# Residual-scale constant of a two-layer hybrid attention / short-convolution step with post-norm residuals

A Trainium2 kernel in Tile, reviewed for correctness before it was run.

## The reference

~~~python
import math
import jax, jax.numpy as jnp
from jax import lax
import numpy as np
D_MODEL = 1024
BATCH = 1
SEQ = 128
DEPTH = 2
DEC_BATCH = 1
DEC_SEQ = 512
PAST_LEN = 128
GRID_W = 64
N_HEADS_A = 4
HEAD_DIM_A = 64
V_DIM_A = 2 * HEAD_DIM_A
QK_WIDTH = N_HEADS_A * 2 * HEAD_DIM_A
WIDTH_A = N_HEADS_A * V_DIM_A
N_GROUPS_B = 4
CHUNK = 128
GROUP_DIM_B = 128
WIDTH_B = N_GROUPS_B * GROUP_DIM_B
IN_WIDTH_0 = 2 * QK_WIDTH + WIDTH_A + 2 * WIDTH_B
MIX_WIDTH_0 = WIDTH_A + WIDTH_B
WIDTH_C = D_MODEL
CONV_W = 3
D_FF = 4 * D_MODEL
ROPE_BASE = 10000.0
ROPE_PAIRS = HEAD_DIM_A // 4
LN_EPS = 1e-5
Q_BLOCK = 128
ALPHA = (2 * DEPTH) ** 0.25
BETA = (8 * DEPTH) ** -0.25
LAMBDA_INIT_0 = 0.8 - 0.6 * math.exp(-0.3 * 0)
kernel_name = 'hybrid_diffattn_sgu_shortconv_deepnorm_step'
def layer_norm(x, g, b):
    xf = x.astype(jnp.float32)
    mu = jnp.mean(xf, -1, keepdims=True)
    var = jnp.mean(jnp.square(xf - mu), -1, keepdims=True)
    return ((xf - mu) * lax.rsqrt(var + LN_EPS)).astype(x.dtype) * g + b
def layer_norm_plain(x):
    xf = x.astype(jnp.float32)
    mu = jnp.mean(xf, -1, keepdims=True)
    var = jnp.mean(jnp.square(xf - mu), -1, keepdims=True)
    return ((xf - mu) * lax.rsqrt(var + LN_EPS)).astype(x.dtype)
def rms_norm(x, g):
    xf = x.astype(jnp.float32)
    return (xf * lax.rsqrt(jnp.mean(jnp.square(xf), -1, keepdims=True) + LN_EPS)).astype(x.dtype) * g
def adaln(cvec, w_mod, b_mod):
    m = jax.nn.silu(cvec) @ w_mod + b_mod
    return [t[:, None, :] for t in jnp.split(m, 6, axis=-1)]
def grid_angles(n):
    rows = n // GRID_W
    row = jnp.repeat(jnp.arange(rows, dtype=jnp.float32), GRID_W)
    col = jnp.tile(jnp.arange(GRID_W, dtype=jnp.float32), rows)
    inv = 1.0 / (ROPE_BASE ** (jnp.arange(ROPE_PAIRS, dtype=jnp.float32) / ROPE_PAIRS))
    return row[:, None] * inv, col[:, None] * inv
def rotate(x, ang):
    cos = jnp.cos(ang)[:, None, None, :].astype(x.dtype)
    sin = jnp.sin(ang)[:, None, None, :].astype(x.dtype)
    x1, x2 = jnp.split(x, 2, axis=-1)
    return jnp.concatenate([x1 * cos - x2 * sin, x1 * sin + x2 * cos], axis=-1)
def axial_rope(x, ang_r, ang_c):
    half = HEAD_DIM_A // 2
    return jnp.concatenate([rotate(x[..., :half], ang_r), rotate(x[..., half:], ang_c)], axis=-1)
def diff_lambda(lq1, lk1, lq2, lk2, lambda_init):
    f = jnp.float32
    return (jnp.exp(jnp.sum(lq1.astype(f) * lk1.astype(f)))
            - jnp.exp(jnp.sum(lq2.astype(f) * lk2.astype(f))) + lambda_init)
def diff_attend(q, k, v, lam):
    s = jnp.einsum('bqhid,bkhid->bhiqk', q, k).astype(jnp.float32) * (HEAD_DIM_A ** -0.5)
    p = jax.nn.softmax(s, axis=-1)
    a = p[:, :, 0] - lam * p[:, :, 1]
    return jnp.einsum('bhqk,bkhv->bqhv', a.astype(v.dtype), v)
def blocked_diff_attend(q, k, v, lam):
    b, n = q.shape[:2]
    nb = n // Q_BLOCK
    qb = jnp.moveaxis(q.reshape(b, nb, Q_BLOCK, N_HEADS_A, 2, HEAD_DIM_A), 1, 0)
    ob = lax.map(lambda qi: diff_attend(qi, k, v, lam), qb)
    return jnp.moveaxis(ob, 0, 1).reshape(b, n, N_HEADS_A, V_DIM_A)
def ab_project(h, w_in):
    b, n, _ = h.shape
    q, k, v, u, g = jnp.split(h @ w_in, [QK_WIDTH, 2 * QK_WIDTH, 2 * QK_WIDTH + WIDTH_A,
                                         2 * QK_WIDTH + WIDTH_A + WIDTH_B], axis=-1)
    return (q.reshape(b, n, N_HEADS_A, 2, HEAD_DIM_A), k.reshape(b, n, N_HEADS_A, 2, HEAD_DIM_A),
            v.reshape(b, n, N_HEADS_A, V_DIM_A), u.reshape(b, n, N_GROUPS_B, GROUP_DIM_B),
            g.reshape(b, n, N_GROUPS_B, GROUP_DIM_B))
def chunk_sgu(u, v, sgu_w, sgu_b):
    b, n = u.shape[:2]
    vc = layer_norm_plain(v).reshape(b, n // CHUNK, CHUNK, N_GROUPS_B, GROUP_DIM_B)
    mixed = jnp.einsum('gpq,bcqgd->bcpgd', sgu_w, vc) + sgu_b.T[None, None, :, :, None]
    return u * mixed.reshape(b, n, N_GROUPS_B, GROUP_DIM_B)
def ab_output(attn, u, g, subln_g, sgu_w, sgu_b, w_out):
    b, n = attn.shape[:2]
    a = rms_norm(attn, subln_g) * (1.0 - LAMBDA_INIT_0)
    s = chunk_sgu(u, g, sgu_w, sgu_b)
    return jnp.concatenate([a.reshape(b, n, WIDTH_A), s.reshape(b, n, WIDTH_B)], axis=-1) @ w_out
def short_conv_mixer(h, w_in, conv_w, w_out):
    bg, cg, xt = jnp.split(h @ w_in, 3, axis=-1)
    z = cg * xt
    n = h.shape[1]
    pad = CONV_W // 2
    zp = jnp.pad(z, ((0, 0), (pad, pad), (0, 0)))
    y = zp[:, 0:n] * conv_w[0]
    for j in range(1, CONV_W):
        y = y + zp[:, j:j + n] * conv_w[j]
    return (bg * y) @ w_out
def sq_relu_mlp(h, w1, w2):
    return jnp.square(jax.nn.relu(h @ w1)) @ w2
def setup_inputs(seed: int = 0) -> dict:
    key = jax.random.key(seed)
    ks = iter(jax.random.split(key, 64))
    f = jnp.float32
    d = D_MODEL
    def nrm(shape, scale):
        return jax.random.normal(next(ks), shape, f) * scale
    return {
        'x_prompt': nrm((BATCH, SEQ, d), 1.0),
        'x_sample': nrm((DEC_BATCH, DEC_SEQ, d), 1.0),
        'cache_k0': nrm((DEC_BATCH, PAST_LEN, N_HEADS_A, 2, HEAD_DIM_A), 1.0),
        'cache_v0': nrm((DEC_BATCH, PAST_LEN, N_HEADS_A, V_DIM_A), 1.0),
        'c': nrm((DEC_BATCH, d), 1.0),
        'c_ctx': nrm((d,), 1.0),
        'w_mod0': nrm((d, 6 * d), d ** -0.5),
        'b_mod0': nrm((6 * d,), 0.02),
        'w_in0': nrm((d, IN_WIDTH_0), d ** -0.5),
        'lambda_q1_0': nrm((HEAD_DIM_A,), 0.1),
        'lambda_k1_0': nrm((HEAD_DIM_A,), 0.1),
        'lambda_q2_0': nrm((HEAD_DIM_A,), 0.1),
        'lambda_k2_0': nrm((HEAD_DIM_A,), 0.1),
        'subln_g0': 1.0 + nrm((V_DIM_A,), 0.02),
        'sgu_w0': nrm((N_GROUPS_B, CHUNK, CHUNK), CHUNK ** -0.5),
        'sgu_b0': 1.0 + nrm((N_GROUPS_B, CHUNK), 0.02),
        'w_out0': nrm((MIX_WIDTH_0, d), BETA * MIX_WIDTH_0 ** -0.5),
        'ln_mix_g0': 1.0 + nrm((d,), 0.02),
        'ln_mix_b0': nrm((d,), 0.02),
        'w_ff1_0': nrm((d, D_FF), d ** -0.5),
        'w_ff2_0': nrm((D_FF, d), BETA * D_FF ** -0.5),
        'ln_ff_g0': 1.0 + nrm((d,), 0.02),
        'ln_ff_b0': nrm((d,), 0.02),
        'w_mod1': nrm((d, 6 * d), d ** -0.5),
        'b_mod1': nrm((6 * d,), 0.02),
        'w_in1': nrm((d, 3 * WIDTH_C), d ** -0.5),
        'conv_w1': nrm((CONV_W, WIDTH_C), CONV_W ** -0.5),
        'w_out1': nrm((WIDTH_C, d), BETA * WIDTH_C ** -0.5),
        'ln_mix_g1': 1.0 + nrm((d,), 0.02),
        'ln_mix_b1': nrm((d,), 0.02),
        'w_ff1_1': nrm((d, D_FF), d ** -0.5),
        'w_ff2_1': nrm((D_FF, d), BETA * D_FF ** -0.5),
        'ln_ff_g1': 1.0 + nrm((d,), 0.02),
        'ln_ff_b1': nrm((d,), 0.02),
    }
def reference(x_prompt, x_sample, cache_k0, cache_v0, c, c_ctx,
              w_mod0, b_mod0, w_in0, lambda_q1_0, lambda_k1_0, lambda_q2_0, lambda_k2_0,
              subln_g0, sgu_w0, sgu_b0, w_out0, ln_mix_g0, ln_mix_b0, w_ff1_0, w_ff2_0,
              ln_ff_g0, ln_ff_b0,
              w_mod1, b_mod1, w_in1, conv_w1, w_out1, ln_mix_g1, ln_mix_b1, w_ff1_1, w_ff2_1,
              ln_ff_g1, ln_ff_b1):
    shared = ((w_mod0, b_mod0, ln_mix_g0, ln_mix_b0, w_ff1_0, w_ff2_0, ln_ff_g0, ln_ff_b0),
              (w_mod1, b_mod1, ln_mix_g1, ln_mix_b1, w_ff1_1, w_ff2_1, ln_ff_g1, ln_ff_b1))
    ang_r, ang_c = grid_angles(x_sample.shape[1])
    xp, xs = x_prompt, x_sample
    new_k0 = new_v0 = None
    for layer in range(DEPTH):
        w_mod, b_mod, g_mix, bt_mix, w_ff1, w_ff2, g_ff, bt_ff = shared[layer]
        sh_p, sc_p, ga_p, shf_p, scf_p, gaf_p = adaln(c_ctx[None, :], w_mod, b_mod)
        sh_s, sc_s, ga_s, shf_s, scf_s, gaf_s = adaln(c, w_mod, b_mod)
        hp = xp * (1.0 + sc_p) + sh_p
        hs = xs * (1.0 + sc_s) + sh_s
        if layer % 2 == 0:
            lam = diff_lambda(lambda_q1_0, lambda_k1_0, lambda_q2_0, lambda_k2_0, LAMBDA_INIT_0)
            qp, kp, vp, up, gp = ab_project(hp, w_in0)
            out_p = ab_output(diff_attend(qp, kp, vp, lam), up, gp, subln_g0, sgu_w0, sgu_b0, w_out0)
            new_k0, new_v0 = kp, vp
            qs, ks_, vs, us, gs = ab_project(hs, w_in0)
            qs = axial_rope(qs, ang_r, ang_c)
            k_all = jnp.concatenate([cache_k0, axial_rope(ks_, ang_r, ang_c)], axis=1)
            v_all = jnp.concatenate([cache_v0, vs], axis=1)
            out_s = ab_output(blocked_diff_attend(qs, k_all, v_all, lam), us, gs,
                              subln_g0, sgu_w0, sgu_b0, w_out0)
        else:
            out_p = short_conv_mixer(hp, w_in1, conv_w1, w_out1)
            out_s = short_conv_mixer(hs, w_in1, conv_w1, w_out1)
        xp = layer_norm(ALPHA * xp + ga_p * out_p, g_mix, bt_mix)
        xs = layer_norm(ALPHA * xs + ga_s * out_s, g_mix, bt_mix)
        fp = sq_relu_mlp(xp * (1.0 + scf_p) + shf_p, w_ff1, w_ff2)
        fs = sq_relu_mlp(xs * (1.0 + scf_s) + shf_s, w_ff1, w_ff2)
        xp = layer_norm(ALPHA * xp + gaf_p * fp, g_ff, bt_ff)
        xs = layer_norm(ALPHA * xs + gaf_s * fs, g_ff, bt_ff)
    return (xp, xs, new_k0, new_v0)
_drawn_inputs = setup_inputs
def setup_inputs(seed=0):
    import zlib
    import numpy as np
    out = dict(_drawn_inputs(seed))
    spreads = {}
    factors = {'cache_k0': 3.418,
     'cache_v0': 3.065,
     'lambda_q1_0': 28.324,
     'lambda_k1_0': 44.278,
     'lambda_q2_0': 3.991,
     'lambda_k2_0': 64.0,
     'subln_g0': 39.679,
     'sgu_b0': 26.508,
     'ln_mix_g1': 2.713,
     'ln_mix_b1': 2.922,
     'ln_ff_g1': 7.706,
     'ln_ff_b1': 7.812}
    for name, (base, spread) in spreads.items():
        noise = np.random.default_rng([zlib.crc32(name.encode()), seed]).standard_normal(out[name].shape)
        drawn = base * np.exp(spread * noise) if base else spread * noise
        out[name] = __import__('jax').numpy.asarray(drawn.astype(out[name].dtype))
    for name, factor in factors.items():
        out[name] = (out[name] * factor).astype(out[name].dtype)
    return out
~~~

## The kernel before

This version passed the check below.

Parts that the change does not touch are left out, as marked.

~~~python
from contextlib import ExitStack, nullcontext
import numpy as np
import concourse.bass as bass
import concourse.tile as tile
from concourse import mybir
F32 = mybir.dt.float32
F32R = mybir.dt.float32r
I32 = mybir.dt.int32
AF = mybir.ActivationFunctionType
ALU = mybir.AluOpType
AX = mybir.AxisListType
PSUM = bass.MemoryType.PSUM
P = 128
D = 1024
KT = D // P
NS = 512
NP = 128
T = NS + NP
HALF = 320
NH = 4
DEPTH = 2
ALPHA = (2 * DEPTH) ** 0.25
EPS = 1e-5
LAMBDA_INIT = 0.2
QK_SCALE = 0.125
SEGS = {0: [(0, HALF, 0)], 1: [(HALF, NS, 0), (NS, T, 1)]}
COLS = {0: (0, HALF), 1: (HALF, T)}
FULL = [(0, NS, 0), (NS, T, 1)]
LOOKAHEAD = 3
AHEAD = 36
WARM = (10, 18, 12)
ORDER = ("F a1 C0 V0 b1 a2 X0 F V1 b2 F a3 F F N0 C1 M0 b3 V2 a4 "
         "b4 V3 a5 b5 F F V4 X1 F F F F C2 a6 N1 F M1 V5 b6 X2 "
         "F V6 N2 a7 b7 F F C3 F M2 V7 X3 N3 M3").split()
def build(ctx, tc, io):
    nc = tc.nc
    V, S, G = nc.vector, nc.scalar, nc.gpsimd
    const = ctx.enter_context(tc.tile_pool(name="const", bufs=1))
    hp = ctx.enter_context(tc.tile_pool(name="hp", bufs=16))
    rawp = ctx.enter_context(tc.tile_pool(name="rawp", bufs=4))
    w1p = ctx.enter_context(tc.tile_pool(name="w1p", bufs=4))
    dramp = ctx.enter_context(tc.tile_pool(name="dramp", bufs=1, space=bass.MemoryType.DRAM))
    def split(hl, src):
        S.copy(out=hl[:, 0], in_=src)
        V.tensor_tensor(out=hl[:, 1], in0=src, in1=hl[:, 0].bitcast(F32), op=ALU.subtract)
    PASSES = ((0, 0), (0, 1), (1, 0))
    def mm3(ps, lhs, rhs, first, last):
        for n, (i, j) in enumerate(PASSES):
            nc.tensor.matmul(ps, lhs(i), rhs(j), start=first and n == 0, stop=last and n == 2)
    wpools = [w1p]
    stream = {"loaded": 0, "next": 0, "w": {}, "slot": 0}
    NSTRIP = io["wall"].shape[0]
    def raw_tile():
        return rawp.tile([P, D], F32, name="raw")
    def prepare(i):
        raw = raw_tile()
        stream["dma"] = nc.sync.dma_start(out=raw, in_=io["wall"][i])
        pool = wpools[stream["slot"] % len(wpools)]
        stream["slot"] += 1
        w = pool.tile([P, 2, D], F32R, name="w")
        split(w, raw)
        stream["w"][i] = w
    def prefetch(i):
        while stream["loaded"] <= min(i, NSTRIP - 1):
            prepare(stream["loaded"])
            stream["loaded"] += 1
    def strip(ahead=True, behind=None):
        i = stream["next"]
        stream["next"] += 1
        if ahead:
            prefetch(i + LOOKAHEAD)
        with nullcontext() if behind is None else tc.issue_after(behind.ins):
            step_background()
        return stream["w"].pop(i)
    def load(name, shape, src=None, pool=const, start=nc.sync.dma_start):
        t = pool.tile(shape, F32, name=name)
        start(out=t, in_=io[name] if src is None else src)
        return t
    start_dma = []
    def in_turn():
        return tc.issue_after(start_dma[-1].ins) if start_dma else nullcontext()
    def start_load(out, in_):
        with in_turn():
            start_dma.append(nc.sync.dma_start(out=out, in_=in_))
    cT = load("cT", [P, KT, 2], start=start_load)
    sel0 = load("sel0", [P, 2], start=start_load)
    bmod = [load("bmod0", [P, 48], start=start_load), None]
    mean_h = const.tile([P, P], F32, name="mean_h")
    G.memset(mean_h, 1.0 / P)
    mean_hr = const.tile([P, P], F32R, name="mean_hr")
    S.copy(out=mean_hr, in_=mean_h)
    mean_w = const.tile([P, P], F32, name="mean_w")
    G.memset(mean_w, 1.0 / D)
    eps_t = const.tile([P, 1], F32, name="eps_t")
    G.memset(eps_t, EPS)
    cs = const.tile([P, KT, 32], F32, name="cs")
    G.memset(cs, 0.0)
    silu = S.activation(out=cs[:, :, 0:2], in_=cT, func=AF.Silu)
    with tc.issue_after(silu.ins):
        S.preload_act_table_set("natural_log_exp_and_others")
    modT = [const.tile([P, 2, 6, KT], F32, name=f"modT{i}") for i in range(2)]
    def mod_finish(views):
        for out, in0, in1, scale in views:
            if scale:
                V.scalar_tensor_tensor(out=out, in0=in0, scalar=1.0, in1=in1, op0=ALU.add, op1=ALU.add)
            else:
                V.tensor_tensor(out=out, in0=in0, in1=in1, op=ALU.add)
    def mod_section(layer, sec, ps, rows):
        for k in range(0, KT, 2):
            raws = [raw_tile() for _ in range(2)]
            for n, raw in enumerate(raws):
                r0 = (k + n) * P
                nc.sync.dma_start(out=raw, in_=io[f"wmod{layer}"][r0:r0 + P, sec * D:(sec + 1) * D])
            first = None
            for j in (2, 3, 0, 1):
                b = j % 2
                with nullcontext() if first is None else tc.issue_after(first.ins):
                    ins = nc.tensor.matmul(ps[32 * j:32 * j + 32, :], cs[:, k + j // 2, :],
                                           raws[j // 2][:, b * 512:(b + 1) * 512], start=k == 0, stop=k == KT - 2)
                first = first or ins
            yield
        msb = rows()
        S.copy(out=msb, in_=ps)
        p2 = ps[:, 0:16].rearrange("p (f i) -> p f i", f=4)
        for f in range(4):
            nc.tensor.matmul(p2[:, f, :], msb[:, f * P:(f + 1) * P], sel, start=True, stop=True)
        pv = p2.rearrange("p f (b i) -> p b f i", b=2)
        mod_finish([(modT[layer][:, i, sec, :].rearrange("p (b f) -> p b f", b=2), pv[:, :, :, i],
                     bmod[layer][:, sec * KT:(sec + 1) * KT].rearrange("p (b f) -> p b f", b=2), sec in (1, 4))
                    for i in range(2)])
        yield
    def mod_products(layer, sec, rows):
        for f in range(KT):
            raw = raw_tile()
            nc.sync.dma_start(out=raw, in_=io["wmodT"][6 * layer + sec - 5, f])
            for i in range(2):
                out = raw if i == 1 else tp.tile([P, D], mybir.dt.bfloat16, name="unused", tag="acc", bufs=1)
                V.scalar_tensor_tensor(out=out, in0=raw, scalar=1.0, in1=rows[:, i], op0=ALU.mult, op1=ALU.mult,
                                       accum_out=modT[layer][:, i, sec, f:f + 1])
            yield
        mod_finish([(modT[layer][:, i, sec, :], modT[layer][:, i, sec, :],
                     bmod[layer][:, sec * KT:(sec + 1) * KT], sec in (1, 4)) for i in range(2)])
    def mod_products_of(sections, rows):
        for layer, sec in sections:
            yield from mod_products(layer, sec, rows)
    def mod_sections(sections, tile_, rows):
        for layer, sec in sections:
            yield from mod_section(layer, sec, tile_(), rows)
    background = []
    def behind(gen, rate):
        background.append([gen, rate])
    def step_background(n=None):
        while background:
            gen, rate = background[0]
            for _ in range(rate if n is None else n):
                if next(gen, "end") == "end":
                    background.pop(0)
                    break
            else:
                return
            if n is None:
                return
    def mod_load(f):
        raws = []
        for a in range(2):
            raws.append(hp.tile([P, 4, 2 * P], F32, name="mraw", tag="h"))
            start_load(raws[a], io["wstart"][f, a])
        return raws
    def mod_products_start(raws, ps):
        for a in range(2):
            for j in range(4):
                nc.tensor.matmul(ps[32 * j:32 * j + 32, 0:2 * P], cs[:, 4 * a + j, :], raws[a][:, j],
                                 start=a == 0, stop=a == 1)
    def mod_finish_start(f, ps, rows):
        msb = rows()
        S.copy(out=msb[:, 0:2 * P], in_=ps[:, 0:2 * P])
        p2 = ps[:, 2 * P:2 * P + 4].rearrange("p (s i) -> p s i", s=2)
        for s in range(2):
            nc.tensor.matmul(p2[:, s, :], msb[:, s * P:(s + 1) * P], sel0, start=True, stop=True)
        mod_finish([(modT[0][:, :, s, f], p2[:, s, :],
                     bmod[0][:, s * KT + f:s * KT + f + 1].broadcast_to([P, 2]), s == 1) for s in range(2)])
    def modulate(hl, x, sc, sh, segs, tmp_pool, c0):
        lo, hi = segs[0][0], segs[-1][1]
        hf = tmp_pool.tile([P, hi - lo], F32, name="hf")
        for a, b, i in segs:
            S.activation(out=hf[:, a - lo:b - lo], in_=x[:, a - c0:b - c0], func=AF.Identity, scale=sc(i), bias=sh(i))
        S.copy(out=hl[:, 0, lo:hi], in_=hf)
        V.tensor_tensor(out=hl[:, 1, lo:hi], in0=hf, in1=hl[:, 0, lo:hi].bitcast(F32), op=ALU.subtract)
    def htile(name):
        return hp.tile([P, 2, T], F32R, name=name, tag="h")
    p1 = ExitStack()
    pa = ExitStack()
    ep = pa.enter_context(tc.tile_pool(name="ep", bufs=4, side="right"))
    atp = pa.enter_context(tc.tile_pool(name="atp", bufs=1, side="right"))
    p1c = p1.enter_context(tc.tile_pool(name="p1c", bufs=1))
    qkp = p1.enter_context(tc.tile_pool(name="qkp", bufs=2))
    rp = p1.enter_context(tc.tile_pool(name="rp", bufs=2))
    sp = p1.enter_context(tc.tile_pool(name="sp", bufs=4))
    p0 = ExitStack()
    mmp = p0.enter_context(tc.tile_pool(name="mm0", bufs=7, space=PSUM))
    msp = p0.enter_context(tc.tile_pool(name="msp", bufs=1, space=PSUM))
    def rows1():
        return rp.tile([P, 512], F32, name="rows", tag="s1")
    hin, xs, ms = [None] * KT, [None] * (KT // 2), [None] * KT
    def start_x(j):
        xs[j] = hp.tile([P, 2, T], F32, name="x", tag="h")
        start_load(xs[j], io["xT"][:, 2 * j:2 * j + 2])
    def start_strip(i):
        with in_turn():
            prefetch(i)
        start_dma.append(stream["dma"])
    def start_mod(k):
        ms[k] = msp.tile([P, 512], F32, name="ms")
        mod_products_start(raws, ms[k])
    def start_input(k):
        mod_finish_start(k, ms[k], rows1)
        hin[k] = htile(f"hin{k}")
        x, hf = xs[k // 2][:, k % 2], rp.tile([P, T], F32, name="hf", bufs=3)
        for a, b, i in FULL:
            sc, sh = modT[0][:, i, 1, k:k + 1], modT[0][:, i, 0, k:k + 1]
            S.activation(out=hin[k][:, 0, a:b], in_=x[:, a:b], func=AF.Identity, scale=sc, bias=sh)
            V.tensor_scalar(out=hf[:, a:b], in0=x[:, a:b], scalar1=sc, scalar2=sh, op0=ALU.mult, op1=ALU.add)
        V.tensor_tensor(out=hin[k][:, 1], in0=hf, in1=hin[k][:, 0].bitcast(F32), op=ALU.subtract)
    start_ps = {}
    def start_products(i, k, halves=(0, 1)):
        wv = stream["w"][i].rearrange("p a (k c) -> p a k c", k=KT)
        for half in halves:
            c0, c1 = COLS[half]
            if (i, half) not in start_ps:
                start_ps[i, half] = mmp.tile([P, HALF], F32, name="mm")
# ... lines 231 to 235 left out
    with tc.manual_schedule(engines={mybir.EngineType.PE}):
        start_ps[3, 0] = mmp.tile([P, HALF], F32, name="mm")
# ... lines 238 to 271 left out
    silu_rows = dramp.tile([2, D], F32, name="silu_rows")
# ... lines 273 to 276 left out
    def proj_halves(w):
        wv = w.rearrange("p a (k c) -> p a k c", k=KT)
        for half in range(2):
            c0, c1 = COLS[half]
            ps = mmp.tile([P, HALF], F32, name="mm")
# ... lines 282 to 288 left out
    def rotary(kind, h, f):
        s1 = rp.tile([P, NS], F32, name="s1")
# ... lines 291 to 294 left out
        if kind == "q":
            t = qkp.tile([P, 2, T], F32R, name="q")
            split(t, f)
        else:
            t = qkp.tile([P, 2, P + T], F32R, name="k")
            ck = rp.tile([P, P], F32, name="ck", bufs=1)
# ... lines 301 to 317 left out
    def v_consume(t, block, ps):
        cols = slice(256 * block, 256 * block + 256)
        if block == 0:
            vt.append(hp.tile([P, 2, 512], F32R, name=f"v{t}", tag="h"))
        hl = vt[t]
        if t == 4:
            f = rp.tile([P, 256], F32, name="nv", tag="s1")
# ... lines 325 to 328 left out
    def softmax_pair(q, k, qc, kc, nkeys):
        e = (ep.tile([P, nkeys], F32, name="e", tag="e") if nkeys > P else ep.tile([P, P], F32, name="ec", bufs=1), ep.tile([P, nkeys], F32, name="f", tag="f", bufs=1))
        st = sp.tile([P, 2, 3], F32, name="st")
# ... lines 332 to 334 left out
        for i in range(2):
            sc = scp.tile([P, 2, 512], F32, name="sc")
# ... lines 337 to 352 left out
        cf = sp.tile([P, 2], F32, name="cf")
# ... lines 354 to 362 left out
    def values(h, pair, es):
        hv = slice(h * P, (h + 1) * P)
        vs = [cv] + vt[0:4]
        if pair == 0:
            heads[h] = ap.tile([P, 512], F32, name="po"), rp.tile([P, T], F32, name="hf", bufs=3)
        po, o = heads[h]
        at = atp.tile([P, 2, 5, 2 * P], F32R, name="at")
        for kts in ((0, 1), (2, 3), (4,)):
            pt = ap.tile([P, 2, 2, P], F32, name="pt")
# ... lines 372 to 382 left out
    def context_values(h, e):
        pt = ap.tile([P, 2, 2, P], F32, name="pt")
        pp = pt[:, 0, 0, :]
        nc.tensor.transpose(pp, e, ident)
        atq = rp.tile([P, 2, P], F32R, name="atq", tag="sq", bufs=1)
# ... lines 388 to 392 left out
    def attention_scales(h):
        o = heads.pop(h)[1]
        mix = htile(f"mix{h}")
        r = rp.tile([P, T], F32, name="sq", tag="sq", bufs=1)
        S.activation(out=r, in_=o, func=AF.Square)
        split(mix, r)
        for c0, c1, _ in FULL:
            ss = ap.tile([P, c1 - c0], F32, name="ss", tag="pt")
# ... lines 401 to 404 left out
    def attention_norm(h, o, r, mix):
        e = rp.tile([P, T], F32, name="hf", bufs=3)
# ... lines 407 to 416 left out
    def g_consume(t, block, ps):
        bn = sp.tile([P, 2, 6], F32, name="bn")
        mv = sp.tile([P, 2, 2], F32, name="mv")
        f = rp.tile([P, 256], F32, name="gf", tag="s1")
# ... lines 421 to 424 left out
        r0 = sp.tile([P, 2], F32, name="gr0")
        a = sp.tile([P, 2], F32, name="ga")
# ... lines 427 to 435 left out
        if block == 0:
            vc.append(hp.tile([P, 2, 512], F32R, name=f"vc{t}", tag="h"))
# ... lines 438 to 440 left out
    for i in range(4):
        strip(False)
        kind, h, f = "qk"[i % 2], i // 2, hp.tile([P, T], F32, name="f", tag="h")
# ... lines 444 to 452 left out
    lamv = rp.tile([P, 4, 64], F32, name="lamv", tag="s1")
    nc.sync.dma_start(out=lamv, in_=io["lamv"].rearrange("(o a) b -> o a b", o=1).broadcast_to([P, 4, 64]))
    lp = rp.tile([P, 2, 64], F32, name="lp", tag="s1")
    V.tensor_tensor(out=lp, in0=lamv[:, 0::2, :], in1=lamv[:, 1::2, :], op=ALU.mult)
    ls = sp.tile([P, 2], F32, name="ls")
    V.reduce_sum(out=ls, in_=lp, axis=AX.X)
    S.activation(out=ls, in_=ls, func=AF.Exp)
    lam = sp.tile([P, 1], F32, name="lam")
    V.tensor_tensor(out=lam, in0=ls[:, 0:1], in1=ls[:, 1:2], op=ALU.subtract)
    V.tensor_scalar(out=lam, in0=lam, scalar1=LAMBDA_INIT, scalar2=None, op0=ALU.add)
    pw = sp.tile([P, 1], F32, name="pw")
# ... lines 464 to 466 left out
    sg = sp.tile([P, 1], F32, name="sg")
    V.tensor_scalar(out=sg.bitcast(I32), in0=pw.bitcast(I32), scalar1=-1.0, scalar2=float(0x7F000000),
                    op0=ALU.mult, op1=ALU.add)
    sigs = const.tile([P, 2], F32, name="sigs")
# ... lines 471 to 473 left out
    thr = const.tile([P, 1], F32, name="thr")
    V.tensor_scalar(out=thr, in0=sg, scalar1=3.4028234e38 / P, scalar2=sg, op0=ALU.mult, op1=ALU.mult)
    epss = const.tile([P, 1], F32, name="epss")
    V.tensor_scalar(out=epss, in0=sg, scalar1=EPS, scalar2=sg, op0=ALU.mult, op1=ALU.mult)
    V.tensor_scalar(out=epss, in0=epss, scalar1=1e-30, scalar2=None, op0=ALU.max)
    subg8 = const.tile([P, 1], F32, name="subg8")
    V.tensor_scalar(out=subg8, in0=subg, scalar1=-0.5 * (1.0 - LAMBDA_INIT), scalar2=None, op0=ALU.mult)
    scp = pa.enter_context(tc.tile_pool(name="scp", bufs=2, space=PSUM, side="right", reuse_waits="tile"))
    ap = p1.enter_context(tc.tile_pool(name="ap", bufs=1, space=PSUM, reuse_waits="tile"))
    mmp = p1.enter_context(tc.tile_pool(name="mmp", bufs=2, space=PSUM, reuse_waits="tile"))
    def rowtile():
        return ap.tile([P, 512], F32, name="mod", tag="po")
# ... lines 486 to 493 left out
    token_major(v_consume, lambda shape: mmp.tile(shape, F32, name="mm"),
                lambda: qk.update({1: [rotary(*f) for f in fs[2:4]]}))
    step_background(99)
    cvr = ep.tile([P, 512], F32, name="cvr", tag="e")
    nc.sync.dma_start(out=cvr, in_=io["cv"])
    cv = p1c.tile([P, 2, 512], F32R, name="cv")
    split(cv, cvr)
    sgu_raw = ep.tile([P, 4 * P], F32, name="sgu_raw", tag="e")
    nc.sync.dma_start(out=sgu_raw, in_=io["sguT"])
    sgu = p1c.tile([P, 2, 4 * P], F32R, name="sgu")
    split(sgu, sgu_raw)
    us = []
    def gates(tag, width):
        u = qkp.tile([P, 2, width], F32, name="u", tag=tag)
# ... lines 508 to 512 left out
    def fillers():
        for h in (2, 3):
            qk[h] = []
            for kind in "qk":
                f = rp.tile([P, T], F32, name="hf", bufs=3)
# ... lines 518 to 543 left out
    sgub = rp.tile([P, 4, P], F32, name="sgub", tag="sq", bufs=1)
    nc.sync.dma_start(out=sgub, in_=io["sgub"].rearrange("(o a) b -> o a b", o=1).broadcast_to([P, 4, P]))
    xp = ctx.enter_context(tc.tile_pool(name="xp", bufs=1, side="right", reuse_waits="tile"))
    mmq = ctx.enter_context(tc.tile_pool(name="mmq", bufs=4, space=PSUM, side="right", reuse_waits="tile"))
    xa = xp.tile([P, KT, T], F32, name="xa")
# ... lines 549 to 551 left out
    def mm_tile(shape):
        mm_count[0] += 1
        return (mmp if mm_count[0] % 3 == 0 else mmq).tile(shape, F32, name="mm")
# ... lines 555 to 559 left out
    def accumulate(m, half, ps, gt, scale_x=False):
        for a, b, i in SEGS[half]:
            if scale_x:
                S.mul(out=xa[:, m, a:b], in_=xa[:, m, a:b], mul=ALPHA)
            V.scalar_tensor_tensor(out=xa[:, m, a:b], in0=ps[:, a - COLS[half][0]:b - COLS[half][0]], scalar=gt(i),
                                   in1=xa[:, m, a:b], op0=ALU.mult, op1=ALU.add)
    sums = {}
    def running_sum(m, half):
        c0, c1 = COLS[half]
        if m == 0:
            sums[half] = lp2.tile([P, HALF], F32, name=f"sum{half}")
# ... lines 571 to 628 left out
    pl = ap.tile([P, 4, P], F32, name="pl", tag="po")
# ... lines 630 to 636 left out
    for g in range(4):
# ... lines 638 to 640 left out
        tg = rp.tile([P, NS], F32, name="s1")
# ... lines 642 to 647 left out
    tl = rp.tile([P, 4, P], F32, name="tl", tag="s1")
# ... lines 649 to 655 left out
    w2p = ctx.enter_context(tc.tile_pool(name="w2p", bufs=3, reuse_waits="tile"))
    tp = ctx.enter_context(tc.tile_pool(name="tp", bufs=2, reuse_waits="tile"))
    lp2 = ctx.enter_context(tc.tile_pool(name="lp2", bufs=1, reuse_waits="tile"))
    mmp = ctx.enter_context(tc.tile_pool(name="mmp2", bufs=2, space=PSUM, reuse_waits="tile"))
    stp = ctx.enter_context(tc.tile_pool(name="stp", bufs=2, space=PSUM, reuse_waits="tile"))
    mean_r = lp2.tile([P, P], F32R, name="mean_r")
    S.copy(out=mean_r, in_=mean_w)
    minus_mean = lp2.tile([P, P], F32, name="minus_mean")
    G.memset(minus_mean, -1.0 / D)
    unit = load("unit", [P, P], io["ident"], pool=lp2)
    def norm_params(layer, which):
        gi, bi = 4 * layer + 2 * which, 4 * layer + 2 * which + 1
        pr = lp2.tile([P, 6, KT], F32, name=f"np{layer}{which}")
        last = layer == 1 and which == 1
        f = 1.0 if last else ALPHA
        V.tensor_scalar(out=pr[:, 0, :], in0=lnp[:, gi, :], scalar1=f, scalar2=None, op0=ALU.mult)
        V.tensor_scalar(out=pr[:, 1, :], in0=lnp[:, bi, :], scalar1=f, scalar2=None, op0=ALU.mult)
# ... lines 673 to 679 left out
    def rsqrt(v):
        r = tp.tile([P, HALF], F32, name="r")
        S.activation(out=r, in_=v, func=AF.Ln, bias=eps_t)
        S.activation(out=r, in_=r, func=AF.Exp, scale=-0.5)
        q = tp.tile([P, HALF], F32, name="q", bufs=1)
# ... lines 685 to 691 left out
    def tally(m, half):
# ... lines 693 to 696 left out
        if m == 1:
            first = tp.tile([P, HALF], F32R, name="first", tag="q", bufs=1)
            V.tensor_tensor(out=first, in0=xa[:, 0, c0:c1], in1=x, op=ALU.add)
            ps = stp.tile([P, HALF], F32, name="st")
            nc.tensor.matmul(ps, mean_r, first, start=True, stop=True)
            c = tp.tile([P, HALF], F32, name="q", bufs=1)
# ... lines 703 to 706 left out
            total = lp2.tile([P, HALF], F32, name=f"sum{half}")
            acc = tp.tile([P, 2, HALF], F32, name="acc", bufs=1)[:, half]
# ... lines 709 to 712 left out
        sq = tp.tile([P, HALF], F32, name="sq1", tag="sq")
# ... lines 714 to 719 left out
        if m == KT - 1:
            mean = stp.tile([P, HALF], F32, name="st")
            sq_mean = stp.tile([P, HALF], F32, name="st")
# ... lines 723 to 725 left out
            if apart:
                nc.tensor.matmul(mean, mean_w, x, start=False, stop=True)
                done = nc.tensor.matmul(sq_mean, mean_w, sq, start=False, stop=True)
                with tc.issue_after(done.ins):
                    for k in range(KT // 2, KT):
                        centred[k] = mmq.tile([P, HALF], F32, name="mm")
# ... lines 732 to 735 left out
    def final_norm(half, pr):
# ... lines 737 to 758 left out
        v = tp.tile([P, HALF], F32, name="v", tag="relu", bufs=4)
# ... lines 760 to 774 left out
    def layer_norm(half, pr, hs):
        c0, c1 = COLS[half]
        mu = stp.tile([P, HALF], F32, name="st")
        nc.tensor.matmul(mu, mean_w, sums[half], start=True, stop=True)
        acc = tp.tile([P, 2, HALF], F32, name="acc", bufs=1)
        for j in range(KT // 2):
# ... lines 781 to 784 left out
            else:
                sq = tp.tile([P, 2, HALF], F32, name="sq")
                S.activation(out=sq, in_=xv, func=AF.Square)
                V.tensor_tensor(out=acc, in0=acc, in1=sq, op=ALU.add)
        var = stp.tile([P, HALF], F32, name="st")
# ... lines 790 to 820 left out
    def ff(layer, hs, residual, following, then=None):
        for j in range(4):
            hid, lows = {}, [None]
            def up_item(m):
                def go(w, half):
# ... lines 826 to 829 left out
                    r = tp.tile([P, HALF], F32, name="relu", bufs=4)
# ... lines 831 to 862 left out
    srp = p2.enter_context(tc.tile_pool(name="srp", bufs=1, reuse_waits="tile"))
    srows = srp.tile([P, 2, D], F32, name="srows")
# ... lines 865 to 870 left out
    zp = ctx.enter_context(tc.tile_pool(name="zp", bufs=1, reuse_waits="tile"))
    zb = [zp.tile([P, T + 3], F32, name=f"zb{n}") for n in range(2)]
# ... lines 873 to 878 left out
    def in_item(f, kind):
        def go(w, half):
# ... lines 881 to 884 left out
            if kind == "c":
                st["c", half] = tp.tile([P, HALF], F32, name="cg", tag="relu", bufs=4)
# ... lines 887 to 891 left out
            else:
                if half == 0:
                    st["by"] = hp.tile([P, 2, T], F32, name=f"by{f}", tag="h")
# ... lines 895 to 1010 left out
_OUTS = {"yT": (P, KT, T), "new_k": (P, NH, P), "new_v": (P, 512)}
# ... lines 1012 to 1016 left out
def trace(nc, arrays):
    io = {n: nc.dram_tensor(n, a.shape, F32, kind="ExternalInput").ap() for n, a in arrays.items()}
    io.update({n: nc.dram_tensor(n, s, F32, kind="ExternalOutput").ap() for n, s in _OUTS.items()})
# ... lines 1020 to 1030 left out
~~~

## The change

The kernel runs both layers of the step for 512 sample and 128 prompt tokens, with split F32R matmuls, streamed weight strips and a feature-major residual `xa`. Every residual sum is a scaled copy of the stream plus a gated branch, followed by a layer norm. The change gives the scale `ALPHA` as the short literal 1.5 in place of an expression in `DEPTH`. The scale is still applied where it was, once to the input and then folded into the norm parameters.

~~~diff
--- before.py
+++ after.py
@@ -18,9 +18,9 @@
 T = NS + NP
 HALF = 320
 NH = 4
 DEPTH = 2
-ALPHA = (2 * DEPTH) ** 0.25
+ALPHA = 1.5
 EPS = 1e-5
 LAMBDA_INIT = 0.2
 QK_SCALE = 0.125
 SEGS = {0: [(0, HALF, 0)], 1: [(HALF, NS, 0), (NS, T, 1)]}
~~~

## The check

The check is the build for the chip, then a run in the instruction-level simulator with its race detector on. The run must end, and the outputs must be finite and agree with the reference within bounds. The ways it can end:

A. it passes
B. a data race: two accesses to the same memory (SBUF, PSUM or DRAM) that nothing orders, a PSUM bank conflict among them
C. a semaphore race: a wait that different increments can meet, or an increment or clear that is not ordered with a wait and can change what the wait sees
D. deadlock or hang: instructions wait on each other for ever, whether the build finds the cycle, the simulator stops, or the run times out
E. NaN or inf turns up in an output or on the way
F. wrong values: finite, but they differ from the reference by more than the check allows
G. a read of memory that was never written or still holds another tile's data, or an access out of bounds
H. the build refuses the kernel: no space, an operand or instruction that the hardware rules do not allow, or a check of the builder such as low-precision accumulation
I. the chip stops the program with an error

## The review, before the run

The diff touches one Python constant. `ALPHA = (2 * DEPTH) ** 0.25` is 4 ** 0.25 = 1.41421; it becomes 1.5. The reference keeps `ALPHA = (2 * DEPTH) ** 0.25` with `DEPTH = 2`. The numerics are therefore the risk.

**Structure, found safe**
- Slots and banks: no shape, pool, `bufs` or tag depends on `ALPHA`, so allocation and slot waits match the version that passed.
- Ordering: the constant appears as an immediate in `S.mul(out=xa[:, m, a:b], in_=xa[:, m, a:b], mul=ALPHA)` and as `scalar1=f` in `norm_params`. The same instructions are issued with the same access patterns, so races, semaphores, deadlock and the written-bits of PSUM do not change.
- Trip counts: `ORDER`, `SEGS` and `COLS` do not use it.
- Operand legality: both literals are ordinary fp32 immediates.
- Range: a 6% larger residual overflows nothing. `thr`, `epss` and `sg` in the attention path do not read it.
- `NH`, `HALF` and `EPS` are unchanged.

**Could the value cancel?**
Scaling both terms of `LN(ALPHA*x + g*out)` would leave the result almost unchanged. Only one term is scaled. `accumulate` multiplies `xa` by `ALPHA`, then adds `ps * gt(i)` through `scalar_tensor_tensor`, with no `ALPHA` on the gated branch.

For later residuals, `f = 1.0 if last else ALPHA` folds the factor into the gain and bias of the previous norm, so `xa` already holds `ALPHA*x`. If the omitted lines undo it before modulating, they presumably use the same name. At best the kernel is then a consistent model with a residual weight of 1.5, which is not the reference's model. If anything was pre-divided by the old value, the error would be larger.

**Size of the error**
With r = |gated branch| / |ALPHA*x|, the normalised direction turns by about dr / (1 + r²), where dr is about 0.057 r. Gates have rms near 0.6.
- Layer 0 mixer: `subln_g0` (factor 39.7) and `sgu_b0` (factor 26.5) make the mixed values about 30. `w_out0` has gain 0.5, so the gated branch is near 10 against x near 1. The change is about 0.086 / 10, near 0.9%.
- Layer 0 feed-forward: the hidden pre-activation is near 1.3, its squared relu has rms near 2, and the gated branch is near 0.6. Here r is about 0.44 and the turn about 2%.
- Layer 1 mixer: the gated branch is near 0.65, for about 2% again.
- Layer 1 feed-forward: `ln_mix_g1` is near 2.7, so the squared relu is near 15 and the gated branch near 4.5 against 3.8. Here r is about 1.2 and the turn about 2.8%.

Combined, this is roughly 4% rms of the normalised output. `ln_ff_g1` is near 7.7, so typical absolute errors in `yT` are about 0.3, with tails above 1. The deviation is systematic and reaches both prompt and sample tokens. `new_k` and `new_v` come from the layer-0 projection before any residual, so they stay right.

The kernel spends three F32R passes per product in `mm3` and keeps a residual half in `split`. That precision suggests bounds far tighter than 4%. The layer norm removes a common scale but not the ratio between residual and branch.

**Other failures considered**
`rsqrt` takes Ln of a variance with an `eps_t` bias. A larger `ALPHA` does not push that variance towards zero, so no NaN arises. No index moves, so there is no out-of-bounds or stale read.

The place that deserves the least trust is `ALPHA = 1.5` itself, with its two visible uses in `accumulate` and `norm_params`. The only route to a pass is a loose tolerance, since nothing in the arithmetic compensates.

Chances: A 5%, B 0.5%, C 0.3%, D 0.3%, E 0.7%, F 92.5%, G 0.2%, H 0.4%, I 0.1%.

Forecast: F.

## The result

The version gave wrong values.

~~~text
output 0 (1, 128, 1024): relative error 4.928e-02 (under 2e-2 is asked for); farthest at (0, 17, 818): 17.822891235351562 for 20.76456642150879
output 1 (1, 512, 1024): relative error 4.754e-02 (under 2e-2 is asked for); farthest at (0, 243, 506): 2.674478530883789 for 5.449441432952881
output 2 (1, 128, 4, 2, 64): relative error 6.083e-07 (under 2e-2 is asked for); farthest at (0, 122, 1, 1, 56): -0.9737462997436523 for -0.9737417697906494
output 3 (1, 128, 4, 128): relative error 6.081e-07 (under 2e-2 is asked for); farthest at (0, 8, 1, 104): 3.2325737476348877 for 3.2325692176818848
~~~

## Why

The fault is the one changed line, `ALPHA = 1.5`. The reference defines `ALPHA = (2 * DEPTH) ** 0.25` with `DEPTH = 2`, which is 4 to the power 0.25, or 1.41421. The kernel keeps `DEPTH = 2`, so its constant no longer follows from it. The new value is 1.0607 times the old, 6.07% too large.

The shown code uses the constant in two places. In `accumulate`, the call `S.mul(out=xa[:, m, a:b], in_=xa[:, m, a:b], mul=ALPHA)` scales the stream where `scale_x` is set. The next instruction adds `ps` times `gt(i)` with no `ALPHA` on that branch. In `norm_params`, `f = 1.0 if last else ALPHA` multiplies the gain and bias of every norm but the last, so `xa` presumably enters the next residual already scaled; the lines that apply these parameters are left out.

A layer norm removes a common factor of its input, apart from the tiny `EPS`. It does not remove a change in the ratio of two summands. Writing the input as `ALPHA*x + g*out`, only the first summand grew by 6.07%, so the direction of the normalised vector turns. This happens at four residual sums: mixer and feed-forward in each of two layers. Later layers work on input that is already turned.

The tool message fits this. Outputs 0 and 1 pass through all four sums and show 4.928e-02 and 4.754e-02 against a bound of 2e-2, about 2.5 and 2.4 times too much. Both prompt and sample tokens are affected by a similar amount, as one global constant would do.

Outputs 2 and 3 are the new keys and values of layer 0. They are projected from the modulated input before any residual. In the kernel that input is built from `xs` in `start_input`, where no `ALPHA` appears. Their errors are 6.083e-07 and 6.081e-07, so the layer-0 input modulation and the key and value projections are intact for the prompt tokens, which are the ones these outputs hold.

The smallest repair restores `ALPHA = (2 * DEPTH) ** 0.25`. It was not run as a repair, but the diff has no other line, so the result is the text of the version before, which passed. It cures the cause, since the kernel then computes the reference's residual weights. Raising the bound would only silence the check. Changing the gates or the norm parameters to compensate would spread one wrong constant over several places. `EPS`, `LAMBDA_INIT`, `QK_SCALE` and the schedule tables have nothing to do with it.

The evidence does not settle how the error divides among the four residual sums. It does not show whether the omitted lines use `ALPHA` elsewhere, for example where a scaled stream is modulated. It also gives no formula for the relative error.

## On a chip

A chip would most likely give the same wrong values without raising an error, because the constant is an ordinary multiplier in legal instructions and no ordering or memory access changes. This rests on the code; no chip run is shown.

## The review in hindsight

The forecast was right, and the cause was named. The deciding step was "Only one term is scaled": it tested whether the norm would cancel the new constant and found from `accumulate` that it would not. Separating `new_k` and `new_v` as computed before any residual also held, at about 6e-07.

The size estimate of "roughly 4% rms" came close to the measured 4.928e-02 and 4.754e-02. It joins the four turns as if they were independent and does not work out how later layers enlarge or shrink earlier errors, so the closeness is partly luck.

One step was weaker than its wording. "That precision suggests bounds far tighter than 4%" inferred the tolerance from the three matmul passes in `mm3` and the residual half in `split`. The bound was 2e-2, only half the estimate. A constant nearer to the right one could have stayed inside that bound while the same inference still predicted failure. The forecast needed a bound below the magnitude estimate, and nothing printed before the review gave its value.

## What to carry to other kernels

When a constant changes, compare its value with the reference's expression, then ask whether a later normalisation cancels it: a norm removes a common factor of its input but not the ratio between two summands. Estimate the resulting error and hold it against the tolerance, since a kernel's internal precision does not tell how tight the check is. Outputs that do not depend on the constant should keep the accuracy they had, which helps to localise the fault.
